# A change to a kernel

A Trainium2 kernel in Tile. Each change is traced through the code before it is run; then its result is given, and at the end why.

## The inputs

From the reference program:

~~~python
D_MODEL = 1024
BATCH = 1
SEQ = 1024
DEPTH = 2
CTX_LEN = 256
GRID_W = 64
Q_BLOCK = 128
ROPE_BASE = 10000.0
EPS = 1e-6
GQA_HEADS = 8
GQA_KV_HEADS = 2
GQA_HEAD_DIM = 64
MLA_HEADS = 8
MLA_Q_RANK = 256
MLA_KV_RANK = 128
MLA_NOPE_DIM = 64
MLA_ROPE_DIM = 32
MLA_V_DIM = 64
ATTN_WIDTH = GQA_HEADS * GQA_HEAD_DIM + MLA_HEADS * MLA_V_DIM
ATTN_SPLITS = (GQA_HEADS * GQA_HEAD_DIM, GQA_KV_HEADS * GQA_HEAD_DIM, GQA_KV_HEADS * GQA_HEAD_DIM,
               MLA_Q_RANK, MLA_KV_RANK, MLA_ROPE_DIM, ATTN_WIDTH)
ATTN_IN = (GQA_HEADS + 2 * GQA_KV_HEADS) * GQA_HEAD_DIM + MLA_Q_RANK + MLA_KV_RANK + MLA_ROPE_DIM + ATTN_WIDTH
HY_WIDTH = D_MODEL
HY_ORDER = 2
HY_SHORT = 3
HY_BANDS = 16
HY_EMB = 1 + 2 * HY_BANDS
HY_FFN = 64
HY_FAST_DECAY = 0.3
HY_SLOW_DECAY = 1.5
HY_DECAY_TARGET = 1e-2
CONV_CH = D_MODEL // 2
CONV_WIDTH = 31
SB_HEADS = 8
SB_HEAD_DIM = 64
SB_WIDTH = SB_HEADS * SB_HEAD_DIM
EV_IN = 2 * CONV_CH + 3 * SB_WIDTH
EV_OUT_IN = CONV_CH + SB_WIDTH
def setup_inputs(seed=0):
    out = dict(first_inputs(seed))
    for name, value in second_inputs(seed + 1).items():
        if name != "x":
            out[name + "_2"] = value
    return out
def setup_inputs(seed=0):
    import zlib
    import numpy as np
    out = dict(_drawn_inputs(seed))
    spreads = {}
    factors = {'attn_q_norm': 5.718,
     'attn_k_norm': 7.489,
     'mla_q_norm': 6.615,
     'hy_conv_b': 17.534,
     'hy_freq': 4.135,
     'ev_dw_b_2': 3.386,
     'ev_ln_b_2': 4.556,
     'ev_q_g_2': 3.668,
     'ev_k_g_2': 5.114,
     'od_rg_b_2': 25.375,
     'od_ig_b_2': 8.0,
     'hy_ffn_b2': 3.209}
    for name, (base, spread) in spreads.items():
        noise = np.random.default_rng([zlib.crc32(name.encode()), seed]).standard_normal(out[name].shape)
        drawn = base * np.exp(spread * noise) if base else spread * noise
        out[name] = __import__('jax').numpy.asarray(drawn.astype(out[name].dtype))
    for name, factor in factors.items():
        out[name] = (out[name] * factor).astype(out[name].dtype)
    return out
~~~

## The kernel

This version passes the check below. Parts that the changes do not touch are left out, as marked.

~~~python
import math
import numpy as np
import concourse.bass as bass
import concourse.tile as tile
from concourse import mybir
F32 = mybir.dt.float32
F32R = mybir.dt.float32r
I32 = mybir.dt.int32
U32 = mybir.dt.uint32
AF = mybir.ActivationFunctionType
ALU = mybir.AluOpType
AX = mybir.AxisListType
PSUM = bass.MemoryType.PSUM
# ... lines 14 to 49 left out
class Kern:
# ... lines 51 to 62 left out
    def mm3(self, ps, wh, wl, xh, xl, first, last):
        nc = self.nc
        nc.tensor.matmul(ps, wh, xh, start=first, stop=False)
        nc.tensor.matmul(ps, wh, xl, start=False, stop=False)
        nc.tensor.matmul(ps, wl, xh, start=False, stop=last)
    def act(self, out, in_, func, **kw):
# ... lines 69 to 84 left out
        self.act_run.append(ins)
# ... lines 86 to 188 left out
    def phase_a(self, first, lat_ab, ctx_ab):
        tc = self.tc
        with tc.tile_pool(name="a_dram", bufs=1, space=DRAM) as dr:
# ... lines 192 to 196 left out
            self._a_project(first, lat_ab, ctx_ab, S)
# ... lines 198 to 228 left out
    def _a_project(self, first, lat_ab, ctx_ab, S):
        tc, nc, a = self.tc, self.nc, self.a
        PARTS = ((0, 512), (512, 512), (T, TC))
        with tc.tile_pool(name="a_h", bufs=1) as hp, tc.tile_pool(name="a_w", bufs=2) as wp:
            hh = hp.tile([P, KT, TK], F32R, name="hh")
            hl = hp.tile([P, KT, TK], F32R, name="hl")
            x0_pool, ps0, xt, r = first
            ps0.release()
            pp = tc.alloc_tile_pool(name="a_ps", bufs=8, space=PSUM)
            with tc.tile_pool(name="a_x", bufs=2) as xp:
# ... lines 239 to 295 left out
            def store(x, dst, off, step, hs, d, pitch, part, rep=1):
                t0, n = part
                hl_ = [tp.tile([P, 512], F32R, name="st" + q, tag="st" + q)[:x.shape[0], :n] for q in "hl"]
# ... lines 299 to 407 left out
    def _a_attend(self, o, S):
        tc, nc = self.tc, self.nc
        NK = TK // P
        with tc.tile_pool(name="at_in", bufs=2) as ip, tc.tile_pool(name="at_w", bufs=2) as wp, \
                tc.tile_pool(name="at_s", bufs=1, space=PSUM) as sp, \
                tc.tile_pool(name="at_t", bufs=3, space=PSUM) as tp, \
                tc.tile_pool(name="at_p", bufs=1, space=PSUM) as pp:
# ... lines 415 to 418 left out
            st = {}
            def load(h):
# ... lines 421 to 436 left out
                else:
# ... lines 438 to 450 left out
                    else:
                        d["kv"] = st[h - 1]["kv"]
# ... lines 453 to 461 left out
                else:
                    d["o"], d["g"] = st[h - 1]["o"], st[h - 1]["g"]
                st[h] = d
            def guess(h, g, j, mx):
                q, k = st[h]["guess"]
# ... lines 467 to 471 left out
            def guess_row(h, g, mx):
# ... lines 473 to 475 left out
                nc.scalar.copy(st[h]["row"][:, g * 512:(g + 1) * 512], r[0:1])
            def main(h, g, kb, acc, ps_o):
                d = st[h]
                ks = slice(kb * P, (kb + 1) * P)
                qs = slice(g * 512, (g + 1) * 512)
                ps = tp.tile([P, 512], F32, name="st", tag="st")
# ... lines 482 to 494 left out
            def finish(h, g, ps_o, accs):
                d = st[h]
# ... lines 497 to 522 left out
            for i, (h, g) in enumerate(todo):
# ... lines 524 to 533 left out
                for kb in range(NK):
                    pend.append(main(h, g, kb, acc, ps_o))
# ... lines 536 to 544 left out
    def out_proj(self, o, w, x, gate_col, x_src=None):
        tc, nc = self.tc, self.nc
        with tc.tile_pool(name="o_x", bufs=1) as xp, tc.tile_pool(name="o_w", bufs=2) as wp, \
                tc.tile_pool(name="o_ps", bufs=4, space=PSUM) as pp:
# ... lines 549 to 598 left out
    def hy_spectra(self, ks, invn):
        tc, nc, a = self.tc, self.nc, self.a
        with tc.tile_pool(name="sp_c", bufs=1) as cp, tc.tile_pool(name="sp_w", bufs=2) as wp, \
                tc.tile_pool(name="sp_ps", bufs=6, space=PSUM) as pp, \
                tc.tile_pool(name="sp_pf", bufs=2, space=PSUM) as pf:
# ... lines 604 to 607 left out
            with tc.tile_pool(name="sp_m", bufs=1) as mp:
# ... lines 609 to 645 left out
            with tc.tile_pool(name="sp_s", bufs=2) as sp:
                gen = None
                for o in range(2):
                    for ch in range(4):
                        sh = [sp.tile([P, 8, 256], F32R, name=f"sd{i}", tag=f"sd{i}") for i in range(4)]
                        sh.append(sp.tile([P, 256], F32, name="skip", tag="skip"))
# ... lines 652 to 659 left out
    def _filters(self, o, ch, sh, invn, const, wp, pf):
# ... lines 661 to 680 left out
        for i in range(4):
# ... lines 682 to 684 left out
            for d in range(2):
# ... lines 686 to 702 left out
                fb.append(f)
# ... lines 704 to 725 left out
                for mat, j in terms:
                    for kr in range(2):
                        self.mm3(ps[:, m], fh[:, kr, mat, ms], fl[:, kr, mat, ms], sh[2 * d][:, j * 2 + kr],
                                 sh[2 * d + 1][:, j * 2 + kr], c == 0, c == n - 1 and not skip)
                        c += 1
                if skip:
                    nc.tensor.matmul(ps[:, m], self.ones1, sh[4], start=False, stop=True)
            next(beside, None)
            self.step()
            return ps.rearrange("p m c -> p (m c)")
        def w(name, bufs=2):
            return wp.tile([P, 512], F32, name=name, tag=name, bufs=bufs)
        TT, GT = nc.vector.tensor_tensor, nc.gpsimd.tensor_tensor
        ADD, SUB = ALU.add, ALU.subtract
        for d in range(2):
            kt = [w("kt", 4) for _ in range(4)]
            c0, c2, s1, s2 = (0, 2, ((1, 1), (3, 3)), ((5, 1), (8, 3))) if d == 0 else \
                (4, 6, ((5, 1), (7, 3)), ((1, 1), (9, 3)))
            p2 = base(d, ((c2, 2),))
            e2 = w("e2", 3)
            nc.scalar.copy(e2, p2)
            p0 = base(d, ((c0, 0),), d == 0)
            u, v, qs = w("ku"), w("kv"), w("kq")
            TT(out=u, in0=p0, in1=e2, op=ADD)
            TT(out=v, in0=p0, in1=e2, op=SUB)
            b = base(d, s1)
            q = base(d, s2)
            nc.scalar.copy(qs, q)
            TT(out=kt[0], in0=b, in1=u, op=ADD)
            TT(out=kt[1], in0=u, in1=b, op=SUB)
            GT(out=kt[2], in0=qs, in1=v, op=ADD if d == 0 else SUB)
            GT(out=kt[3], in0=v, in1=qs, op=SUB if d == 0 else ADD)
            for q in range(4):
                nc.sync.dma_start(ks[o, ch, :, 2 * q + d].rearrange("p m c -> p (m c)"), kt[q])
        for _ in beside:
            pass
    def hy_project(self, x, x_pool, ab, parts):
        tc, nc, a = self.tc, self.nc, self.a
        with tc.tile_pool(name="b_h", bufs=1) as hp, tc.tile_pool(name="b_w", bufs=2) as wp, \
                tc.tile_pool(name="b_ps", bufs=2, space=PSUM) as ps1, \
                tc.tile_pool(name="b_pp", bufs=3, space=PSUM) as pp:
            hh = hp.tile([P, KT, T], F32R, name="hh")
            hl = hp.tile([P, KT, T], F32R, name="hl")
            self.norm_h(x, ab, hh, hl, ps1)
            x_pool.release()
            fwd = self.hy_conv_load()
            tp = tc.alloc_tile_pool(name="b_t", bufs=2)
            for n in range(32):
                self.step(3)
                if n % 2 == 0:
                    wc = self.wload(wp, a["w_hy_in"][:, n * 1024:(n + 2) * 1024], KT, 256)
                ps = pp.tile([P, T], F32, name="pj", tag="pj")
                self.proj_tile(ps, wc, n % 2 * P, hh, hl)
                u = tp.tile([P, T], F32, name="u", tag="u", bufs=4)
                j = n if n < 16 else 16 + (n - 16) // 2
                if n < 16 or n % 2 == 0:
                    cw = [self.vec("hy_conv_w", 24 * i + j) for i in range(3)]
                    nc.scalar.activation(u, ps, AF.Identity, bias=self.vec("hy_conv_b", j), scale=cw[1])
                    nc.vector.scalar_tensor_tensor(out=u[:, 1:], in0=ps[:, :T - 1], scalar=cw[0], in1=u[:, 1:],
                                                   op0=ALU.mult, op1=ALU.add)
                    nc.vector.scalar_tensor_tensor(out=u[:, :T - 1], in0=ps[:, 1:], scalar=cw[2], in1=u[:, :T - 1],
                                                   op0=ALU.mult, op1=ALU.add)
                    if n >= 16:
                        gated = u
                        continue
                else:
                    self.act(u, ps, AF.Silu)
                    nc.gpsimd.tensor_tensor(out=u, in0=u, in1=gated, op=ALU.mult)
                nc.sync.dma_start(parts[j], u)
            tp.release()
        return fwd
    def hy_conv_load(self):
        pool = self.tc.alloc_tile_pool(name="c_c", bufs=1, side="right")
        m = [pool.tile([P, 2, 8, 256], F32R, name="c_f" + q) for q in "hl"]
        for i, t in enumerate(m):
            for h in range(2):
                self.nc.gpsimd.dma_start(t[:, h], self.a["dft_f"][i][:, h, 0:8])
        return pool, m
    def hy_conv(self, fwd, ks, invn, parts, z1, zo):
        tc, nc = self.tc, self.nc
        f_pool, (fh, fl) = fwd
        V, G = nc.vector, nc.gpsimd
        ADD, SUB, MUL = ALU.add, ALU.subtract, ALU.mult
        units = ((0, 0), (0, 1), (0, 2), (1, 0), (0, 3), (1, 1), (1, 2), (1, 3))
        with tc.tile_pool(name="c_w", bufs=2) as wp, tc.tile_pool(name="c_p4", bufs=4, space=PSUM) as pp, \
                tc.tile_pool(name="c_pt", bufs=2, space=PSUM) as pt_p, \
                tc.tile_pool(name="c_py", bufs=2, space=PSUM) as py_p:
            gh, gl = [wp.tile([P, 2, 8, 256], F32R, name="c_g" + q, bufs=1) for q in "hl"]
            def w2(name):
                return wp.tile([P, 2, 512], F32, name=name, tag="w", bufs=10)
            def tt(e, out, x, y, op):
                e.tensor_tensor(out=out, in0=x, in1=y, op=op)
                return out
            st = [{"o": o, "q": q, "src": (z1 if o else parts), "y": {}} for o, q in units]
            def load_u(d):
                d["us"] = []
                for c in range(2):
                    u = wp.tile([P, T], F32, name="u", tag="u", bufs=2)
                    nc.sync.dma_start(u, d["src"][d["q"] * 2 + c])
                    d["us"].append(u.rearrange("p (k r j) -> p j k r", k=2, j=4))
            def load_k(d, v):
                k = wp.tile([P, 2, 512], F32, name="kk", tag="kk", bufs=4)
                nc.sync.dma_start(k, ks[d["o"], d["q"], :, 2 * v:2 * v + 2].rearrange("p v m c -> p v (m c)"))
                d.setdefault("k", []).append(k)
            def load_x(d, c):
                ct = d["q"] * 2 + c
                x = wp.tile([P, T], F32, name="part", tag="part", bufs=2)
                nc.sync.dma_start(x, parts[8 * (d["o"] + 1) + ct])
                return x
            def residues(d, i):
                if i == 0:
                    d["uh"] = wp.tile([P, 8, 256], F32R, name="uh", tag="uh", bufs=1)
                    d["ul"] = wp.tile([P, 8, 256], F32R, name="ul", tag="ul", bufs=1)
                ps = pt_p.tile([P, 2, 2, P], F32, name="pt", tag="pt")
                for kr in range(2):
                    for c in range(2):
                        nc.tensor.transpose(ps[:, kr, c], d["us"][c][:, i, kr], self.ident)
                self.split(d["uh"][:, 2 * i:2 * i + 2], d["ul"][:, 2 * i:2 * i + 2],
                           ps.rearrange("p k c n -> p k (c n)"))
            def transform(d, i):
                def base(mat, j):
                    ps = pp.tile([P, 2, 256], F32, name="fb", tag="fb")
                    for m in range(2):
                        ms = slice(m * P, (m + 1) * P)
                        for kr in range(2):
                            self.mm3(ps[:, m], fh[:, kr, mat, ms], fl[:, kr, mat, ms], d["uh"][:, j * 2 + kr],
                                     d["ul"][:, j * 2 + kr], kr == 0, kr == 1)
                    return ps.rearrange("p m c -> p (m c)")
                j0, sine = i // 2, i % 2
                if i == 0:
                    d["X"], d["Y"], d["Z"], d["W"] = [None] * 4
                e = wp.tile([P, 512], F32, name="e", tag="e")
                nc.scalar.copy(e, base(4 * sine + j0 + 2, j0 + 2))
                p0 = base(4 * sine + j0, j0)
                plus = "Y" if j0 else "X"
                if not sine:
                    d[plus] = w2(plus)
                if i in (0, 1):
                    d["ZW"[i]] = w2("ZW"[i])
                tt(V, d[plus][:, sine], p0, e, ADD)
                if i == 1:
                    tt(V, d["W"][:, 1], e, p0, SUB)
                else:
                    tt(V, d["W"][:, 0] if sine else d["Z"][:, j0], p0, e, SUB)
            def spread(d, i):
                x, y = ("X", "Y") if i == 0 else ("Z", "W")
                x, y = d[x], d[y]
                s = w2("us")
                tt(V, s, x, y, ADD)
                tt(G if i else V, y, x, y, SUB)
                d.setdefault("u", []).extend((s, y))
            def product(d, v, e):
                u, k = d["u"][v], d["k"][v]
                t, y = w2("t"), w2("y")
                tt(e, t, u, k, MUL)
                tt(e, u, u, k[:, ::-1], MUL)
                tt(e, y[:, 0], t[:, 0], t[:, 1], SUB)
                tt(e, y[:, 1], u[:, 0], u[:, 1], ADD)
                d["y"][v] = y
            def gather(d, i):
                y0, y1 = d["y"][2 * i], d["y"][2 * i + 1]
                if i == 0:
                    d["ae"] = tt(V, w2("ae"), y0, y1, ADD)
                    d["bf"] = tt(G, y1, y0, y1, SUB)
                else:
                    d["ch"], d["gd"] = w2("ch"), w2("gd")
                    tt(V, d["ch"][:, 0], y0[:, 0], y1[:, 0], ADD)
                    tt(V, d["ch"][:, 1], y0[:, 1], y1[:, 1], SUB)
                    tt(G, d["gd"][:, 0], y0[:, 1], y1[:, 1], ADD)
                    tt(V, d["gd"][:, 1], y0[:, 0], y1[:, 0], SUB)
            PAIRS = (("ae", "ch", ADD, (0, 6)), ("bf", "gd", ADD, (1, 5)), ("ae", "ch", SUB, (2, 4)),
                     ("bf", "gd", SUB, (3, 7)))
            def merge(d, i):
                if i == 0:
                    d["ph"] = wp.tile([P, 8, 512], F32R, name="ph", tag="ph", bufs=1)
                    d["pl"] = wp.tile([P, 8, 512], F32R, name="pl", tag="pl", bufs=1)
                x, y, op, (r0, r1) = PAIRS[i]
                t = tt(G if i == 1 else V, w2("pq") if i < 2 else d[y], d[x], d[y], op)
                step = r1 - r0
                hi, lo = [q[:, r0:r1 + (1 if step > 0 else -1):step] for q in (d["ph"], d["pl"])]
                nc.scalar.copy(hi, t)
                return lambda: tt(G if i == 1 else V, lo, t, hi.bitcast(F32), SUB)
            def inverse(d, c, h):
                if h == 0:
                    d.setdefault("xy", []).append((wp.tile([P, T], F32, name="yo", tag="yo", bufs=2), load_x(d, c)))
                py = py_p.tile([P, 2, 256], F32, name="py", tag="py")
                for j in range(2):
                    k = 0
                    for m in range(2):
                        for i in range(2):
                            r = i * 4 + h * 2 + j
                            cs = slice(m * 256 + c * P, m * 256 + (c + 1) * P)
                            self.mm3(py[:, j], d["ph"][:, r, cs], d["pl"][:, r, cs], gh[:, m, r], gl[:, m, r],
                                     k == 0, k == 3)
                            k += 1
                return py
            def output(d, c, h, py):
                ct = d["q"] * 2 + c
                y, x = [t.rearrange("p (r j) -> p j r", j=4)[:, 2 * h:2 * h + 2] for t in d["xy"][c]]
                nc.vector.scalar_tensor_tensor(out=y, in0=py, scalar=invn[:, d["o"] * 8 + ct:d["o"] * 8 + ct + 1],
                                               in1=x, op0=MUL, op1=MUL)
# ... lines 927 to 958 stand in the diff
                if s == 0:
                    for i, t in enumerate((gh, gl)):
# ... lines 961 to 974 stand in the diff
        with tc.tile_pool(name="e_h", bufs=1) as hp, tc.tile_pool(name="e_w", bufs=2) as wp, \
                tc.tile_pool(name="e_ps", bufs=2, space=PSUM) as ps1, \
                tc.tile_pool(name="e_pp", bufs=3, space=PSUM) as pp:
            hh = hp.tile([P, KT, T], F32R, name="hh")
            hl = hp.tile([P, KT, T], F32R, name="hl")
            self.norm_h(x, ab, hh, hl, ps1)
            x_pool.release()
            tp = tc.alloc_tile_pool(name="e_t", bufs=2)
            U = T + 30
            wc = None
            for n in range(4):
                ps = []
                for g in range(2):
                    wc = self.wload(wp, a["w_ev_in"][:, (n * 2 + g) * 1024:(n * 2 + g + 1) * 1024], KT, P)
                    p = pp.tile([P, T], F32, name="pj", tag="pj")
                    self.proj_tile(p, wc, 0, hh, hl)
                    ps.append(p)
                sg = tp.tile([P, T], F32, name="sg", tag="sg", bufs=1)
                self.act(sg, ps[1], AF.Sigmoid)
                u = tp.tile([P, U], F32, name="u", tag="u")
                nc.vector.memset(u[:, 0:30], 0.0)
                nc.vector.tensor_tensor(out=u[:, 30:], in0=ps[0], in1=sg, op=ALU.mult)
                acc = o[:, n]
                nc.scalar.activation(acc, u[:, 30:], AF.Identity, bias=self.vec("ev_dw_b", n),
                                     scale=self.vec("ev_dw_w", 30 * 4 + n))
                accp = tp.tile([P, T], F32, name="accp", tag="accp", bufs=1)
                first = True
                for j in range(30):
                    src = u[:, j:j + T]
                    wcol = self.vec("ev_dw_w", j * 4 + n)
                    if j % 3 == 2:
                        t = tp.tile([P, T], F32, name="ct", tag="ct")
                        nc.scalar.mul(accp if first else t, src, wcol)
                        if not first:
                            nc.gpsimd.tensor_tensor(out=accp, in0=accp, in1=t, op=ALU.add)
                        first = False
                    else:
                        nc.vector.scalar_tensor_tensor(out=acc, in0=src, scalar=wcol, in1=acc, op0=ALU.mult,
                                                       op1=ALU.add)
                nc.gpsimd.tensor_tensor(out=acc, in0=acc, in1=accp, op=ALU.add)
            for n in range(8):
                if n % 2 == 0:
                    wc = self.wload(wp, a["w_ev_in"][:, (8 + n) * 1024:(10 + n) * 1024], KT, 256)
                ps = pp.tile([P, T], F32, name="pj", tag="pj")
                self.proj_tile(ps, wc, n % 2 * P, hh, hl)
                for t in (0, 512):
                    r = self.norm_rstd([ps[:, t:t + 512]], self.blk64, tp, ps1, 512)
                    x = tp.tile([P, 512], F32, name="y", tag="y")
                    nc.vector.scalar_tensor_tensor(out=x, in0=ps[:, t:t + 512],
                                                   scalar=self.evq8 if n < 4 else self.vec("ev_k_g"), in1=r,
                                                   op0=ALU.mult, op1=ALU.mult)
                    hi = tp.tile([P, 512], F32R, name="sth", tag="sth")
                    lo = tp.tile([P, 512], F32R, name="stl", tag="stl")
                    self.split(hi, lo, x)
                    dst = S["eq"] if n < 4 else S["ek"]
                    for i, q in enumerate((hi, lo)):
                        nc.gpsimd.dma_start(
                            ap_of(dst, (n % 4) * 2 * P * T + i * 64 * T + t, [[P * T, 2], [T, 64], [1, 512]]), q)
            for c in range(2):
                wc = self.wload(wp, a["w_ev_in"][:, (16 + 2 * c) * 1024:(18 + 2 * c) * 1024], KT, 256)
                for b in range(8):
                    ps = ps1.tile([P, 512], F32, name="mm", tag="mm")[:, :256]
                    bs = slice(b * P, (b + 1) * P)
                    for k in range(KT):
                        self.mm3(ps, hh[:, k, bs], hl[:, k, bs], wc[0][:, k], wc[1][:, k], k == 0, k == KT - 1)
                    t = tp.tile([P, 4, 2, 64], F32R, name="vhl", tag="vhl")
                    src = ps.rearrange("p (h e) -> p h e", e=64)
                    nc.scalar.copy(t[:, :, 0], src)
                    nc.vector.tensor_tensor(out=t[:, :, 1], in0=src, in1=t[:, :, 0].bitcast(F32), op=ALU.subtract)
                    nc.gpsimd.dma_start(S["ev"][4 * c:4 * c + 4, :, b, :].rearrange("h p e -> p h e"),
                                        t.rearrange("p h a e -> p h (a e)"))
            tp.release()
    def ev_norm(self, o):
        tc, nc = self.tc, self.nc
        with tc.tile_pool(name="n_t", bufs=2) as tp, tc.tile_pool(name="n_ps", bufs=2, space=PSUM) as pp:
            for t in (0, 512):
                ts = slice(t, t + 512)
                s = [tp.tile([P, 512], F32, name="s", tag=f"s{i}") for i in range(2)]
                nc.gpsimd.tensor_tensor(out=s[0], in0=o[:, 0, ts], in1=o[:, 1, ts], op=ALU.add)
                nc.vector.tensor_tensor(out=s[1], in0=o[:, 2, ts], in1=o[:, 3, ts], op=ALU.add)
# ... lines 1055 to 1064 left out
    def ev_attend(self, o, S):
        tc, nc, a = self.tc, self.nc, self.a
        with tc.tile_pool(name="s_in", bufs=2) as ip, tc.tile_pool(name="s_w", bufs=2) as wp, \
                tc.tile_pool(name="s_z", bufs=2, space=PSUM) as zp, \
                tc.tile_pool(name="s_t", bufs=2, space=PSUM) as tp, \
                tc.tile_pool(name="s_o", bufs=2, space=PSUM) as pp:
            mask = ip.tile([P, P], F32, name="mask", bufs=1)
            nc.sync.dma_start(mask, a["triu"])
            st = {}
            def load(h):
# ... lines 1075 to 1082 left out
                st[h] = d
            def weights(h, j):
                d = st[h]
# ... lines 1086 to 1102 left out
            def pair(h, g, ws):
                d = st[h]
                ps_o = pp.tile([P, 256], F32, name="po", tag="po")
                nk = 2 * g + 2
                for c in range(0, nk, 2):
                    pt = tp.tile([P, 2, 2, P], F32, name="pt", tag="pt")
                    last = c + 2 == nk
                    for b in range(2):
                        for j in range(2):
                            if last and b == 1 and j == 0:
# ... lines 1113 to 1116 left out
                    if last:
# ... lines 1118 to 1121 left out
                    for b in range(2):
                        q0 = P if last and b == 1 else 0
                        for x, t in enumerate((th, tl)):
                            nc.tensor.matmul(ps_o[:, q0:], d["v"][:, c + b], t[:, b, q0:],
                                             start=c == 0 and b == 0 and x == 0, stop=last and b == 1 and x == 1)
# ... lines 1127 to 1139 left out
    def od_mixer(self, x, x_pool, ab, o):
        tc, nc, a = self.tc, self.nc, self.a
        with tc.tile_pool(name="d_h", bufs=1) as hp, tc.tile_pool(name="d_w", bufs=2) as wp, \
                tc.tile_pool(name="d_ps", bufs=2, space=PSUM) as ps1, \
                tc.tile_pool(name="d_pp", bufs=3, space=PSUM) as pp:
# ... lines 1145 to 1150 left out
            for n in range(8):
# ... lines 1152 to 1171 left out
                for g in range(2):
# ... lines 1173 to 1177 left out
                    gt.append(r)
# ... lines 1179 to 1217 left out
    def moe_clear(self, M):
        with self.tc.tile_pool(name="m_z", bufs=1) as zp:
# ... lines 1220 to 1223 left out
    def _moe_route(self, x, x_pool, ab, M, rt):
        tc, nc, a = self.tc, self.nc, self.a
        V = nc.vector
# ... lines 1227 to 1231 left out
        with tc.tile_pool(name="r_c", bufs=1) as cp, tc.tile_pool(name="r_t", bufs=2) as tp, \
                tc.tile_pool(name="r_ps", bufs=2, space=PSUM) as pp, \
                tc.tile_pool(name="r_pt", bufs=2, space=PSUM) as pt_p:
# ... lines 1235 to 1410 left out
    def _moe_blocks(self, layer, R, M):
        tc, nc, a = self.tc, self.nc, self.a
        SP = (mybir.EngineType.SP,)
        with tc.tile_pool(name="k_w", bufs=8) as wp, tc.tile_pool(name="k_t", bufs=2) as tp, \
                tc.tile_pool(name="k_ph", bufs=3, space=PSUM) as ph, \
                tc.tile_pool(name="k_pg", bufs=1, space=PSUM) as pg, \
                tc.tile_pool(name="k_pt", bufs=1, space=PSUM) as pt_p, \
                tc.tile_pool(name="k_py", bufs=1, space=PSUM) as py:
            def weights(e):
                out = []
                for n in ("w1", "w3", "w2"):
                    src = a["ex_" + n][layer][bass.ds(e, 1)].rearrange("o p c -> (o p) c")
                    k = 4 if n != "w2" else 2
                    for half in range(2):
# ... lines 1425 to 1431 left out
                        for q in range(k):
                            out.append([t.rearrange("p (k c) -> p k c", k=k)[:, q] for t in (hi, lo)])
# ... lines 1434 to 1445 left out
            def block(w, x, dst):
                hs = []
                for i in range(2):
# ... lines 1449 to 1451 left out
                    hs.append(p)
# ... lines 1453 to 1462 left out
                y = py.tile([P, D], F32, name="y", tag="y")
# ... lines 1464 to 1488 left out
    def _moe_combine(self, x, gate_col, R, M):
        tc, nc = self.tc, self.nc
        with tc.tile_pool(name="f_t", bufs=2) as tp, tc.tile_pool(name="f_ps", bufs=4, space=PSUM) as pp:
            for h in range(2):
                acc = []
                for j in range(4 * h, 4 * h + 4):
                    y = []
                    for i in range(2):
# ... lines 1497 to 1500 left out
                        y.append(t)
# ... lines 1502 to 1505 left out
                    acc.append(s)
# ... lines 1507 to 1519 left out
    def final_norm(self, x):
        nc = self.nc
        with self.tc.tile_pool(name="fn_t", bufs=2) as pool, \
                self.tc.tile_pool(name="fn_ps", bufs=2, space=PSUM) as pp:
# ... lines 1524 to 1528 left out
    def program(self, out):
        tc, nc, a = self.tc, self.nc, self.a
        with tc.tile_pool(name="const", bufs=1) as cp, tc.tile_pool(name="dram", bufs=1, space=DRAM) as dr:
# ... lines 1532 to 1548 left out
            first = self.a_prefetch()
# ... lines 1550 to 1552 left out
            o, o_pool = self.phase_a(first, lat, ctx)
            x, xp = self.x_tile()
            with tc.tile_pool(name="mod", bufs=1) as mp:
# ... lines 1556 to 1561 left out
            with tc.tile_pool(name="mod", bufs=1) as mp:
# ... lines 1563 to 1570 left out
            with tc.tile_pool(name="o", bufs=1) as op:
# ... lines 1572 to 1576 left out
            for l in range(2):
                mm, mb = m[f"s{l}"], f"mod_b{l}"
                self.to_dram(x, res[1])
                with tc.tile_pool(name="o", bufs=1) as op:
# ... lines 1581 to 1597 left out
def pack_w(w, chunks):
    k = w.shape[0] // P
    out, o = [], 0
    for c in chunks:
        out.append(w[:, o:o + c].reshape(k, P, c).transpose(1, 0, 2).reshape(P, k * c))
# ... lines 1603 to 1625 left out
def hyena_consts():
# ... lines 1627 to 1637 left out
    for fn in (np.cos, np.sin):
        for j in range(4):
            ang = ((2 * f[None, :] + 1) * (4 * r[:, None] + j)) % 4096
            mats.append(fn(np.pi * ang / 2048.0))
# ... lines 1642 to 1758 left out
~~~

## The check

Each version is built for the chip and then run in the instruction-level simulator with its race detector on. The run must end, and the outputs must be finite and agree with the reference within bounds. A version can fail by a data race, a semaphore race, a deadlock, NaN or inf, wrong values, a read of memory that it has not written, or a refusal by the build. The simulator fills memory that was never written with NaN and refuses most reads of bytes that still belong to an earlier tile. Tile gives a tile its slot at its first write; tiles of one tag take their slots in the order in which the code first writes them, while other ready work may be reordered; a deadlock over slots is found when the kernel is built.

## Change 1, to the kernel above

~~~diff
--- before.py
+++ after.py
@@ -927,32 +927,16 @@
                 if h:
                     nc.sync.dma_start((zo if d["o"] else z1)[ct], d["xy"][c][0])
             n = len(st)
-            load_u(st[0])
-            for s in range(n + 2):
-                first = st[s] if s < n else None
+            for s in range(-1, n + 2):
+                after = st[s + 1] if s + 1 < n else None
+                first = st[s] if 0 <= s < n else None
                 mid = st[s - 1] if 1 <= s <= n else None
                 last = st[s - 2] if s >= 2 else None
-                py = []
+                if after:
+                    load_u(after)
                 if mid:
                     product(mid, 0, V)
                     product(mid, 1, G)
-                if first:
-                    residues(first, 0)
-                for i in range(4):
-                    if first and i < 3:
-                        residues(first, i + 1)
-                    if last:
-                        py.append(inverse(last, i // 2, i % 2))
-                    if last and i:
-                        output(last, (i - 1) // 2, (i - 1) % 2, py[i - 1])
-                if mid:
-                    product(mid, 2, V)
-                    product(mid, 3, G)
-                    gather(mid, 0)
-                if last:
-                    output(last, 1, 1, py[3])
-                if s + 1 < n:
-                    load_u(st[s + 1])
                 for i in range(4 if first else 0):
                     transform(first, i)
                     load_k(first, i)
@@ -961,14 +945,25 @@
                         for h in range(2):
                             nc.gpsimd.dma_start(t[:, h], self.a["dft_i"][i][:, h])
                 if mid:
-                    gather(mid, 1)
-                trail = [merge(mid, i) for i in (0, 2, 1)] if mid else []
+                    product(mid, 2, V)
+                    product(mid, 3, G)
+                    gather(mid, 0)
                 for i in range(2 if first else 0):
                     spread(first, i)
+                if last:
+                    py = []
+                    for i in range(4):
+                        py.append(inverse(last, i // 2, i % 2))
+                        if i:
+                            output(last, (i - 1) // 2, (i - 1) % 2, py[i - 1])
+                    output(last, 1, 1, py[3])
                 if mid:
-                    trail.append(merge(mid, 3))
-                for t in trail:
-                    t()
+                    gather(mid, 1)
+                    trail = [merge(mid, i) for i in (0, 2, 1, 3)]
+                    for t in trail:
+                        t()
+                for i in range(4 if after else 0):
+                    residues(after, i)
         f_pool.release()
     def ev_mixer(self, x, x_pool, ab, o, S):
         tc, nc, a = self.tc, self.nc, self.a
~~~

### Trace

1. The diff, hunk by hunk.
   - The loop now runs `s` from -1 to n+1 and binds `after = st[s + 1]`.
   - `load_u(after)` moves to the head of the trip (tag `u`, 2 slots; reads `parts` or `z1`).
   - The residues leave the head, and the inverse/output interleaving and the old mid-trip `load_u` go (tags `uh`, `ul`, `pt`, `py`, `yo`, `part`).
   - `transform` and `load_k` of `first` now come before `product(mid, 2)`, `product(mid, 3)` and `gather(mid, 0)` (tags `w`, `kk`, `fb`).
   - `spread` moves up. Inverse and output of `last` follow it, then `gather(mid, 1)` and four merges with their trails (`ph`, `pl`). `residues(after, i)` ends the trip.

2. Trip bounds. n = 8.
   - At s = -1, `after` is st[0] and the rest are None: load, then residues.
   - At s = 0, `first` is st[0], and `gh`/`gl` are loaded.
   - At s = 7, `after` is None because 8 < 8 fails; `first` is st[7] and `mid` is st[6].
   - At s = 9, `last` is st[7]. All eight units are loaded, transformed, multiplied and inverted once. This closes.

3. Tag `w`, 10 slots, steady trip in code order.
   - At the start, mid's `u` holds 4.
   - Product 0 adds t and y (6), then frees t and u[0] (4). Product 1 does the same (4).
   - Transforms add X, Z, W, Y (8).
   - Product 2 reaches 10 and returns to 8; so does product 3.
   - `ae` makes 9, and y0 frees (8). Each spread makes 9 and frees X or Z (8).
   - `ch` and `gd` make 10; y2 and y3 free (8).
   - Merge 0's `pq` makes 9, merge 2 frees `ae` (8), and merge 1's `pq` makes 9. Merge 3 writes into `gd`.
   - The peak is 10 of 10, so it fits in code order.

4. Tag `kk`, 4 slots. Does `load_k(first, 2)` block for ever at s = 1?
   - Mid's k[0] and k[1] are freed by products 0 and 1, so loads 0 and 1 of `first` get slots.
   - Load 2 needs mid's k[2], which is freed by `product(mid, 2)`, later in the code.
   - That product runs on Vector. It needs k[2], which is already loaded, u[2], and two `w` slots that come after X, Z, W, Y.
   - The transforms read `uh`, `ul`, `fh` and `fl`, not the new k tiles. None of these waits on load 2, which sits on the SP queue.
   - Other ready work may pass a blocked first write, so the load only waits. There is no cycle in the printed lines.

5. Single-slot tags.
   - `uh`/`ul`: `transform(first, 3)` is their last reader, and `residues(after, 0)` rewrites them at the end of the same trip, after it.
   - `ph`/`pl`: `inverse(last)` reads them before `merge(mid, 0)` takes the slot.
   - Input tiles `u`: `load_u(after)` at the head follows the previous trip's residues, which read the old pair. All three orders hold.

6. PSUM and outputs.
   - `py` has 2 slots: inverse 0, inverse 1, output 0, inverse 2, output 1, inverse 3, output 2, output 3. At most two are live.
   - `pt` and `fb` keep their uses; the pools are 4 + 2 + 2 banks.
   - `yo` and `part` take two tiles per unit, one for each c, and each is freed after its h = 1 output.
   - Engines of the tensor operations are unchanged. No GpSimd operation gains a PSUM operand: `spread`, `product` and `gather` work on SBUF tiles, which the Trainium skill's PSUM page requires for that engine.

7. Merges. The order 0, 2, 1, 3 keeps `ae + ch` before `ch` is overwritten by `ae - ch`, and `bf + gd` before `bf - gd`. The trails read the `pq`, `ch` and `gd` results together with `hi`, and no later operation alters them. Values here are kept.

8. The moved `load_u`. Who writes the bytes before it reads them?
   - The source is `"src": (z1 if o else parts)`, read as `nc.sync.dma_start(u, d["src"][d["q"] * 2 + c])`.
   - The writer is `output`, in `nc.sync.dma_start((zo if d["o"] else z1)[ct], d["xy"][c][0])` under `if h`.
   - `units` is unchanged: 0 is (0,0), 1 is (0,1), 2 is (0,2), 3 is (1,0), 4 is (0,3), 5 is (1,1), 6 is (1,2), 7 is (1,3).
   - Unit i outputs when it is `last`, at s = i + 2. Unit j is loaded at s = j - 1.

9. Each o = 1 unit by hand.
   - Unit 3 needs z1[0] and z1[1] from unit 0, which are output at s = 2. Its load is also at s = 2. In the old order `output(last, 1, 1, py[3])` preceded `load_u(st[s + 1])`. In the new order `load_u(after)` opens the trip, and the outputs come after the transforms and spreads.
   - Unit 5 needs unit 1 (s = 3) and is loaded at s = 4, so it holds.
   - Unit 6 needs unit 2 (s = 4) and is loaded at s = 5, so it holds.
   - Unit 7 needs unit 4 (s = 6) and is loaded at the head of s = 6, so it is early as well.

10. Could scheduling rescue unit 3?
    - Tile takes its dependencies from the order in which the code accesses a tensor. The load now stands before the store, so the tracked edge is write-after-read: the store waits for the load.
    - The Trainium skill's DMA page says that a dependent DMA must wait on the earlier one's completion semaphore. Here no earlier write exists to wait for.
    - At the head of s = 2 no unit has yet been `last`, so the convolution has stored nothing to `z1`.
    - The allocation of `z1` is in left-out lines. The printed code shows no other writer of it.

11. Effect. The loads of both `u` tiles of st[3] read DRAM bytes that were never written, NaN in the simulator. Unit 7 repeats this for z1[6] and z1[7], which unit 4 stores only later in trip 6.

12. Weighing. The `w` peak of exactly 10 and the early `kk` loads close without a cycle. The reads of `z1[0]` and `z1[1]` before their stores are certain on every schedule, since program order itself places them first. The forecast is a failure as a read of memory never written. NaN surfacing downstream is the nearest alternative label for the same fault.

Verdict before the run: it reads memory that it has not written, or goes out of bounds (chance of passing: 3 in 100).

### Result

The version produced NaN or inf.

~~~text
NonfiniteError: z1_120 has 131072 nan elements, 100%
~~~

## Trying a fix

Step 9 found it: st[3] and st[7] load z1 before units 0 and 4 store it. One z1[ct] is 128 × 1024 = 131072 elements, the message's 100%. The repair must put each o = 1 unit four places after its o = 0 unit; the early load_u(after) then stays.

~~~diff
--- before.py
+++ after.py
@@ -807,5 +807,5 @@
         V, G = nc.vector, nc.gpsimd
         ADD, SUB, MUL = ALU.add, ALU.subtract, ALU.mult
-        units = ((0, 0), (0, 1), (0, 2), (1, 0), (0, 3), (1, 1), (1, 2), (1, 3))
+        units = ((0, 0), (0, 1), (0, 2), (0, 3), (1, 0), (1, 1), (1, 2), (1, 3))
         with tc.tile_pool(name="c_w", bufs=2) as wp, tc.tile_pool(name="c_p4", bufs=4, space=PSUM) as pp, \
                 tc.tile_pool(name="c_pt", bufs=2, space=PSUM) as pt_p, \
~~~

Unit i stores z1 at s = i + 2, and unit i + 4 loads it at the head of s = i + 3, for i from 0 to 3. Every store now precedes its load in the code, so Tile tracks a write before a read. Tile counts, tags and engines stay the same, so the `w` peak remains 10. The remaining risk is a fault that the early NaN hid, or a slot cycle through the new z1 edges; neither is visible in the printed lines. Chance of passing: 90 in 100.

The patched version passed the check.

The run confirms that placing each o = 1 unit four places after its o = 0 unit closes the fault (the patched version was not run on a chip). It cures the fault and keeps every line of the change, including the early `load_u(after)`. It gives up the mixed order, in which `(1, 0)` ran before `(0, 3)`. Each `z1` pair is now stored one trip before its load. The try's "must" is too strong: by the printed order, moving `load_u(after)` behind `output(last, 1, 1, py[3])` would also put each store first, at the price of the early load (not run). No other printed place needs mending.

## Why change 1 failed

Tile orders accesses to a tensor as the code writes them, so a load written ahead of the store of its bytes makes the store wait for the load. In the kernel before the change, `load_u(st[s + 1])` stood after `output(last, 1, 1, py[3])`, and that protected the units whose load and producer's store share a trip. A chip would be harmed too: the load would take whatever the DRAM held before the store (not run).

The trace in hindsight. The forecast named the right fault and a failure, but not the label: the verdict expected a read of unwritten memory, and the run reported NaN, which step 12 had given as the nearest alternative. Steps 8 and 9 decided the fault, and both hold. The second early pair, unit 7 with unit 4, is the same fault and is gone in the patched version, where unit 7 needs unit 3, stored at s = 5 and loaded at the head of s = 6. That version also settles the doubts of steps 3 and 4 about `w` and `kk`, whose lines it keeps. Step 10 rested partly on the left-out allocation of `z1`.

To carry over. When a software-pipelined loop moves a load earlier within its trip, compute for each dependent unit the trip of the producer's store and of the load. The store must fall in an earlier trip or, where the trips coincide, stand first in the code.
